# A change to a kernel

A Trainium2 kernel in raw Bass. Each change is traced through the code before it is run; then its result is given, and at the end why.

## The inputs

From the reference program:

~~~python
D_MODEL = 2048
BATCH = 1
SEQ = 256
DEPTH = 1
M_HEADS = 4
M_HEAD_DIM = 256
M_WIDTH = M_HEADS * M_HEAD_DIM
M_CHUNK = 64
M_CONV = 4
A_HEADS = 8
A_HEAD_DIM = 128
A_WIDTH = A_HEADS * A_HEAD_DIM
MOBA_BLOCK = 256
MOBA_TOPK = 3
Q_CHUNK = 16
REL_BUCKETS = 32
REL_MAX_DIST = 128
N_GROUPS = 4
EXP_PER_GROUP = 8
N_EXPERTS = N_GROUPS * EXP_PER_GROUP
TOP_K_IN_GROUP = 2
D_FF_EXPERT = 256
N_BRANCH = 2
RMS_EPS = 1e-6
LN_EPS = 1e-5
IN_COLS = 4 * M_WIDTH + 2 * M_HEADS + 3 * A_WIDTH + N_BRANCH * D_MODEL
kernel_name = 'hybrid_mlstm_moba_hmoe'
_drawn_inputs = setup_inputs
def setup_inputs(seed: int = 0) -> dict:
    key = jax.random.key(seed)
    ks = jax.random.split(key, 20)
    f32 = jnp.float32
    def nrm(k, shape, scale):
        return jax.random.normal(k, shape, f32) * scale
    i_bias = nrm(ks[4], (DEPTH, M_HEADS), 0.1)
    f_bias = jnp.linspace(3.0, 6.0, M_HEADS, dtype=f32)[None, :] + nrm(ks[5], (DEPTH, M_HEADS), 0.1)
    return {
        'x': nrm(ks[0], (BATCH, SEQ, D_MODEL), 1.0),
        'norm1_g': 1.0 + nrm(ks[1], (DEPTH, D_MODEL), 0.02),
        'w_in': nrm(ks[2], (DEPTH, D_MODEL, IN_COLS), D_MODEL ** -0.5),
        'conv_w': nrm(ks[3], (DEPTH, M_CONV, 2 * M_WIDTH), M_CONV ** -0.5),
        'if_bias': jnp.concatenate([i_bias, f_bias], axis=-1),
        'mnorm_g': 1.0 + nrm(ks[6], (DEPTH, M_WIDTH), 0.02),
        'w_branch_m': nrm(ks[7], (DEPTH, M_WIDTH, D_MODEL), M_WIDTH ** -0.5),
        'w_branch_a': nrm(ks[8], (DEPTH, A_WIDTH, D_MODEL), A_WIDTH ** -0.5),
        'w_out': nrm(ks[9], (DEPTH, D_MODEL, D_MODEL), D_MODEL ** -0.5),
        'rel_bias': nrm(ks[10], (REL_BUCKETS, A_HEADS), 0.5),
        'norm2_g': 1.0 + nrm(ks[11], (DEPTH, D_MODEL), 0.02),
        'w_grp': nrm(ks[12], (DEPTH, D_MODEL, N_GROUPS), D_MODEL ** -0.5),
        'b_grp': nrm(ks[13], (DEPTH, N_GROUPS), 0.01),
        'w_exp': nrm(ks[14], (DEPTH, D_MODEL, N_EXPERTS), D_MODEL ** -0.5),
        'b_exp': nrm(ks[15], (DEPTH, N_EXPERTS), 0.01),
        'w1': nrm(ks[16], (DEPTH, N_EXPERTS, D_MODEL, D_FF_EXPERT), D_MODEL ** -0.5),
        'w3': nrm(ks[17], (DEPTH, N_EXPERTS, D_MODEL, D_FF_EXPERT), D_MODEL ** -0.5),
        'w2': nrm(ks[18], (DEPTH, N_EXPERTS, D_FF_EXPERT, D_MODEL), D_FF_EXPERT ** -0.5),
        'final_g': 1.0 + nrm(ks[19], (D_MODEL,), 0.02),
    }
def setup_inputs(seed=0):
    import zlib
    import numpy as np
    out = dict(_drawn_inputs(seed))
    spreads = {}
    factors = {'mnorm_g': 3.285, 'b_grp': 4.928, 'b_exp': 11.581, 'final_g': 8.509, 'norm2_g': 2.76}
    for name, (base, spread) in spreads.items():
        noise = np.random.default_rng([zlib.crc32(name.encode()), seed]).standard_normal(out[name].shape)
        drawn = base * np.exp(spread * noise) if base else spread * noise
        out[name] = __import__('jax').numpy.asarray(drawn.astype(out[name].dtype))
    for name, factor in factors.items():
        out[name] = (out[name] * factor).astype(out[name].dtype)
    return out
~~~

## The kernel

This version passes the check below. Parts that the changes do not touch are left out, as marked.

~~~python
from contextlib import ExitStack, contextmanager
import numpy as np
import concourse.bass as bass
from concourse import mybir
F32 = mybir.dt.float32
F32R = mybir.dt.float32r
I32 = mybir.dt.int32
ALU = mybir.AluOpType
ACT = mybir.ActivationFunctionType
AX = mybir.AxisListType
ds = bass.ds
P = 128
T = 256
TT = T // P
D = 2048
DC = D // P
# ... lines 17 to 56 left out
SLOTS = 64
PAIRS = 2 * T
CHUNKS = T // SLOTS
GROUPS_OUT = TT * D // 512
# ... lines 61 to 78 left out
class Steps:
    def __init__(self, eng, sem):
        self.eng, self.sem, self.n, self.loops = eng, sem, 0, []
    def done(self, ins):
        ins.then_inc(self.sem, 1)
# ... lines 84 to 87 left out
        self.eng.wait_ge(self.sem, value)
# ... lines 89 to 98 left out
def layer(nc, x, norm1_g, w_in, conv_w, if_bias, mnorm_g, w_branch_m, w_branch_a, w_out, rel_bias,
          norm2_g, w_grp, b_grp, w_exp, b_exp, w1, w3, w2, final_g, onehot, out):
    ctx = ExitStack()
    with ctx:
# ... lines 103 to 110 left out
        def sem(name):
            return ctx.enter_context(nc.semaphore(name))
        KB = 1024
        AT_TOK = place["at"]
# ... lines 115 to 118 left out
        AT_QK = AT_GATES + 32 * KB
# ... lines 120 to 139 left out
        fin_g = sb("fin_g", [P, D], at=AT_TOK + 32 * KB)
# ... lines 141 to 145 left out
        before = sb("before", [P, P])
# ... lines 147 to 229 left out
        xe = [sb("xe_a", [P, DC, SLOTS], at=AT_QK), sb("xe_b", [P, DC, SLOTS], at=AT_QK + 4 * KB)]
# ... lines 231 to 250 left out
        x_loaded = [sem("x_loaded_0"), sem("x_loaded_1")]
        par_loaded, late_loaded = sem("par_loaded"), sem("late_params_loaded")
        ident_ready, consts = sem("ident_ready"), sem("consts_ready")
        raw_loaded = [sem(f"raw_loaded{i}") for i in range(RAW)]
        rounded, split, used, acc_free = sem("rounded"), sem("split"), sem("used"), sem("acc_free")
        dve_s, pool_s = sem("dve_step"), sem("pool_step")
        squares, normed, turned, hi_ready, bank_free, first_rounded = (sem(n) for n in (
            "squares", "normed", "turned", "hi_ready", "bank_free", "first_weights_half_rounded"))
        param_turned, param_ready, wif_hi, wif_ready = (sem(n) for n in (
            "param_turned", "param_ready", "wif_hi", "wif_ready"))
        rev_summed, rev_ready, rev_stored, flip_loaded = (sem(n) for n in (
            "rev_summed", "rev_ready", "rev_stored", "bias_loaded"))
        conv_ready, conv_sig, first_tap, silu_done = (sem(n) for n in (
            "conv_ready", "conv_sigmoid", "first_tap", "silu_done"))
        if_products, if_copied, if_summed, absf_ready, expf_ready, onef_ready, lnf_ready, ls_ready, cum_summed, aa_ready = (
 sem(n) for n in ("if_products", "if_copied", "if_summed", "absf_ready", "expf_ready", "onef_ready", "lnf_ready",
                             "ls_ready", "cum_summed", "aa_ready"))
        aa_stored, aa_loaded, negM_ready, max_stored, max_loaded, mt_ready, expm_ready = (
            sem(n) for n in ("aa_stored", "aa_rows_loaded", "negM_ready", "max_stored", "max_rows_loaded", "mt_ready",
                             "expm_ready"))
        o_ready, staged = sem("o_sigmoid_ready"), sem("staged")
        logits, scores, decay_arg, decay_exp = (sem(n) for n in (
            "logits_summed", "scores_summed", "decay_arg", "decay_exp"))
        negmax, prob_exp, prob_ready, scored_ready = (sem(n) for n in (
            "negmax_ready", "prob_exp", "prob_ready", "scored_ready"))
        prob_turned, num_summed, probT_ready, hm_ready, ha_summed, hm_turned, br_hi, br_lo = (
            sem(n) for n in ("prob_turned", "num_summed", "probT_ready", "hm_ready", "ha_summed",
                             "hm_turned", "branch_hi", "branch_lo"))
        root_go, root_done, gate_sig, y_sum, y_hi, y_ready = (sem(n) for n in (
            "root_go", "root_done", "gate_sigmoid", "y_sum", "y_hi", "y_ready"))
        x2_loaded, x2_ready, moe_par, iotas = (sem(n) for n in (
            "x2_loaded", "x2_ready", "expert_params_loaded", "iotas_ready"))
        squares2, x2_turned, x2T_ready, routed, wrt_ready = (sem(n) for n in (
            "squares2", "x2_turned", "x2T_ready", "router_summed", "router_weights_ready"))
        x2hi_ready, x2lo_ready = sem("x2hi_ready"), sem("x2lo_ready")
        lg_summed, lg_ready = sem("logits_by_expert_summed"), sem("logits_by_expert_copied")
        gexp_go, gexp_done, mk_ready, rank_summed, sel_ready, xg_summed, xg_act, xg_dve, tab_ready = (
            sem(n) for n in ("group_exp_go", "group_exp_done", "chosen_ready", "rank_summed",
                             "selection_ready", "gathered", "gathered_even", "gathered_odd",
                             "table_ready"))
        w13_loaded = [[sem(f"{w}_loaded_{h}") for h in ("first", "second")] for w in ("w1", "w3")]
        w2_loaded = [sem(f"w2_loaded{slot}") for slot in range(2)]
        w2_last = [sem(f"w2_last_piece{n}_loaded") for n in range(4)]
        w2_fourteenth = [sem(f"w2_pair14_piece{n}_loaded") for n in range(4)]
        xe_ready, h_parts, sg_ready, hid_ready, hid_turned, hidT_ready, y_summed, ys_ready = (
            sem(n) for n in ("xe_ready", "hidden_parts", "hidden_sigmoid", "hid_ready", "hid_turned",
                             "hidT_ready", "ye_summed", "ye_ready"))
        first_quarter = sem("first_quarter_of_w1_used")
        tile_summed, tile_added, tile_turned, tile_copied = (sem(n) for n in (
            "last_unit_first_tile_summed", "last_unit_first_tile_added", "last_unit_tile_turned", "last_unit_tile_copied"))
        rms_diag_ready, rms_summed, rank_read, x2_whole, x2_final, sel_first, w3_last = (sem(n) for n in (
            "rms_diag_ready", "rms_row_summed", "ranks_and_rms_row_read", "x2_whole", "x2_final", "first_choice_marked",
            "w3_last_quarter_loaded"))
        mix_ready, mix_turned, slots_ready, scattered, added, ys_rounded = (sem(n) for n in (
            "mix_ready", "mix_turned", "slots_ready", "scattered", "added", "ye_rounded"))
        fing_loaded, squares3, squares_total, out_stored, x2g_ready = (sem(n) for n in (
            "final_g_loaded", "squares3", "squares_total", "out_stored", "x2g_ready"))
        out_left = [sem("out_left_0"), sem("out_left_1")]
        out_right = [sem("out_right_0"), sem("out_right_1")]
        dve_x = sem("dve_expert_step")
        win_v = w_in.rearrange("(h k p) n -> p h k n", h=2, p=P)
        wout_v = w_out.rearrange("(h k p) n -> p h k n", h=2, p=P)
        wbm_v = w_branch_m.rearrange("(k p) n -> p k n", p=P)
        wba_v = w_branch_a.rearrange("(k p) n -> p k n", p=P)
        x_v = x.rearrange("(t p) d -> p t d", p=P)
        out_v = out.rearrange("(t p) d -> p t d", p=P)
        w1_v = w1.rearrange("e (p c) f -> p e c f", c=DC)
        w3_v = w3.rearrange("e (p c) f -> p e c f", c=DC)
        w2_v = w2.rearrange("e (p j) n -> p e j n", p=P)
        def group_place(g):
            return g % 4 // 2, g // 4 * 2 + g % 2
        def halves_sum(bank):
            return bank.rearrange("p (a n) -> p n a", a=2)
# ... lines 324 to 330 stand in the diff
        LATE_BANKS = (6, 7, 3, 4, 6, 7, 5, 6)
        PER_BANK = DC // N_BANKS
        def gathered_slots(half):
            return slice(half * T, (half + 1) * T)
        def bank_chunks(j):
            return slice(j * PER_BANK, (j + 1) * PER_BANK)
        def as_chunks(unit):
            return unit.rearrange("p t (q c) -> p t c q", c=DC)
        def by_unit(part, n):
            return part[:].rearrange("p t (c q) -> p t c q", c=DC)[:, :, :, ds(n * (UNIT // DC), UNIT // DC)]
        def residual(i, u):
            return x_unit[:, ds((i % 2) * 2 + u, 1)].rearrange("p a t n -> p (a t) n")
        def columns(x, t, n):
            return x[:, t].rearrange("p (c q) -> p c q", c=DC)[:, :, n * (512 // DC):(n + 1) * (512 // DC)]
        def columns_now(bank):
            return ps[:, bank].rearrange("p (q c) -> p c q", c=DC)
        def by_most(eng, experts):
            eng.wait_ge(tab_ready, 1)
            most = eng.value_load(most_i[0:1, 0:1], min_val=0, max_val=T)
            with eng.If(most < SLOTS + 1):
                experts(1)
            with eng.Else():
                experts(CHUNKS)
            eng.end_ifs()
        @contextmanager
        def passes(eng, chunks, steps=None, per=0):
            if chunks == 1:
                yield 0
            elif steps is None:
                with eng.Fori(0, chunks) as c:
                    yield c
            else:
                with steps.loop(0, chunks, per) as c:
                    yield c
        block = ctx.enter_context(nc.Block())
        @block.sync
        def _(sp):
# ... lines 368 to 373 left out
            def pair(col, half):
                for q in range(PAIR_HALVES):
                    load(q, win_v[:, q % 2, :, ds(col + (q // 2) * UNIT, UNIT)],
                         None if half is None else half + q)
            def pairs(start, units, col, unit):
                with sp.Fori(start, units // 2) as i:
                    pair(i * (2 * UNIT) + col, i * PAIR_HALVES + 2 * unit)
            pair(COL_QK, None)
            sp.dma_start(wif_raw[:], w_in[:, COL_IF:COL_QA].rearrange("(k p) n -> p k n", p=P)).then_inc(late_loaded, 16)
            sp.dma_start(ifb[:], if_bias.partition_broadcast(P)).then_inc(late_loaded, 16)
# ... lines 384 to 418 left out
            def load_steps(b, e, w, first, end, loaded):
                sp.dma_start(w13[b][:, w, first:end], (w1_v, w3_v)[w][:, e, first:end]).then_inc(loaded, 16)
# ... lines 421 to 436 left out
            def experts(chunks):
# ... lines 438 to 460 left out
                for n in range(4):
                    sp.wait_ge(y_summed, 4 * (chunks - 1) + n + 2)
                    cols = slice(n * 512, (n + 1) * 512)
                    for b in range(2):
                        sp.dma_start(w2s[0][b][:, :, cols], w2_v[:, 4 + b, :, cols]).then_inc(w2_loaded[0], 16)
                for i in range(2, HALF_LEAD - 1):
                    next_hidden(i)
                    next_rows(i + 1, (i + 1) % 2)
                next_hidden(HALF_LEAD - 1)
                for i in range(HALF_LEAD, NO_LEAD):
                    rows_free(i)
                    load_rows(i % 2, 0, i * 2)
                    next_hidden(i)
                    load_rows(i % 2, 1, i * 2 + 1)
                with sp.Fori(NO_LEAD // 2, N_PAIRS // 2 - 1) as j:
                    for n in range(2):
                        next_hidden(j * 2 + n)
                        next_rows(j * 2 + n, n)
                for part in range(PARTS):
                    parts_done(LAST - 1, part)
                    for b in range(2):
                        load_part(b, 2 * (LAST - 1) + b, part)
                rows_free(LAST - 1)
                load_rows_in_columns(0, LAST - 1, w2_fourteenth)
                for part in range(PARTS - 1):
                    parts_done(LAST, part)
                    for b in range(2):
                        load_part(b, 2 * LAST + b, part)
                parts_done(LAST, PARTS - 1)
                for first, loaded in ((DC // 2, w13_loaded[1][1]), (DC * 3 // 4, w3_last)):
                    for b in range(2):
                        load_steps(b, 2 * LAST + b, 1, first, first + DC // 4, loaded)
                rows_free(LAST)
                load_rows_in_columns(1, LAST, w2_last)
                load_final_g(chunks)
            def load_rows_in_columns(slot, i, loaded):
                for n in range(4):
                    cols = slice(n * 512, (n + 1) * 512)
                    for b in range(2):
# ... lines 500 to 506 stand in the diff
                                                (1, 2, 4, out_right[1], 2), (0, 2, 4, out_right[0], 2)):
                cols = slice(first * quarter, end * quarter)
                sp.wait_ge(ready, count)
                sp.dma_start(out_v[:, t, cols], fin[:, t, cols]).then_inc(out_stored, 16)
            sp.wait_ge(out_stored, 16 * 5)
        @block.gpsimd
        def _(pool):
            steps = Steps(pool, pool_s)
            for primed in (silu_done, hm_turned, ha_summed, br_lo, y_sum, y_ready, x2_ready, h_parts,
                           mix_turned, hid_turned, hid_ready, hidT_ready, slots_ready, y_summed, ys_ready, scattered, added):
                pool.sem_inc(primed, 1)
            steps.done(pool.memset(ident[:], 0.0))
            pool.affine_select(out=ident[:], in_=ident[:], compare_op=ALU.not_equal, fill=1.0, base=0,
                               pattern=[[-1, P]], channel_multiplier=1).then_inc(ident_ready, 1)
            for m in (before, mask_ts, mask_st):
                last = pool.memset(m[:], 0.0)
            pool.memset(upto[:], 1.0)
            pool.memset(power[:], -0.5)
            steps.done(pool.memset(ones[:], 1.0))
            def choose(m, keep, fill, base, pattern, mult):
                return pool.affine_select(out=m[:], in_=m[:], compare_op=keep, fill=fill, base=base,
                                          pattern=pattern, channel_multiplier=mult)
            choose(upto, ALU.is_ge, 0.0, 0, [[1, P]], -1)
            choose(before, ALU.is_ge, 1.0, 0, [[-1, P]], 1)
            choose(mask_ts, ALU.is_ge, MASKED, 0, [[-1, P]], 1)
            choose(mask_st, ALU.is_ge, MASKED, 0, [[1, P]], -1).then_inc(consts, 1)
            def root(col, n, turn):
                pool.wait_ge(root_go, turn)
                pool.tensor_tensor(stat[:, col:col + n], stat[:, col:col + n], power[:, 0:n], ALU.pow).then_inc(root_done, 1)
            for t in range(TT):
                root(2 + t, 1, t + 1)
            pool.wait_ge(acc_free, UNIT_VO)
            pool.memset(vm_now[:, :, M_DIM:], 1.0)
            with steps.loop(0, M_HEADS, 1) as i:
                pool.wait_ge(hm_turned, i + 1)
                pool.wait_ge(ha_summed, i * 2 + 1)
                pool.tensor_copy(qk_now[:, 0:4], qk[:, ds(i * 4, 4)])
                steps.done(pool.tensor_copy(qk_now[:, 4:8], qk[:, ds(i * 4 + 16, 4)]))
                q_now = qk_now[:, 4:8].rearrange("p (a k) t -> p a k t", k=2)[:, :, 0]
                pool.wait_ge(acc_free, UNIT_VA)
                pool.tensor_copy(vm_now[:, :, 0:M_DIM], tok[:, 0, :, ds(i * M_DIM, M_DIM)])
                pool.tensor_scalar(q_now, q_now, float(A_DIM) ** -0.5, None, ALU.mult)
                pool.wait_ge(acc_free, UNIT_GATES)
                pool.tensor_copy(va_now[:], tok[:, 2, :, ds(i * 2 * A_DIM, 2 * A_DIM)]).then_inc(staged, 1)
                root(36, 2, i + 3)
            pool.wait_ge(x2_ready, UNITS_OUT + 1)
            pool.iota(iota_e[:], pattern=[[1, EXPERTS]], base=-SLOTS, channel_multiplier=0,
                      allow_small_or_imprecise_dtypes=True)
            pool.iota(iota_s[:], pattern=[[1, PAIRS]], base=0, channel_multiplier=0,
                      allow_small_or_imprecise_dtypes=True).then_inc(iotas, 1)
            root(22, TT, M_HEADS + 3)
# ... lines 558 to 565 stand in the diff
            root(42, TT, M_HEADS + 4)
        @block.scalar
        def _(act):
            act.dma_start(param_rows[G1_ROW:CONV_ROW], norm1_g.rearrange("(r c) -> r c", c=P)).then_inc(par_loaded, 16)
            act.dma_start(param_rows[CONV_ROW:MN_ROW], conv_w.rearrange("j (r c) -> (j r) c", c=P)).then_inc(par_loaded, 16)
            act.dma_start(param_rows[MN_ROW:G2_ROW], mnorm_g.rearrange("(r c) -> r c", c=P)).then_inc(par_loaded, 16)
            act.dma_start(param_rows[G2_ROW:PARAM_ROWS], norm2_g.rearrange("(r c) -> r c", c=P)).then_inc(par_loaded, 16)
            for t in range(TT):
                act.wait_ge(x_loaded[t], 16)
                act.activation(xsq[:, t, 0:D // 2], xin[:, t, 0:D // 2], ACT.Square,
                               accum_out=stat[:, t:t + 1]).then_inc(squares, 1)
            def round_half(q, turn, half):
                act.wait_ge(raw_loaded[q % RAW], turn)
                if half is not None:
                    act.wait_ge(used, half - 1)
                act.activation(wsplit[:, q % 2, :, 0], wraw[:, q % RAW], ACT.Copy).then_inc(rounded, 1)
            def round_ahead(u, unit, i, last=False):
                for q in (2 * u + 2, 2 * u + 3):
                    round_half(q, i * 16 + (16 * (unit // 2 + q // RAW) + 16),
                               i * PAIR_HALVES + (2 * unit + q))
            for g in range(DC // 2):
                if g == 0:
                    act.wait_ge(raw_loaded[0], 16)
                    act.activation(wsplit[:, 0, 0:HALF_K // 2, 0], wraw[:, 0, 0:HALF_K // 2], ACT.Copy).then_inc(first_rounded, 1)
                    act.activation(wsplit[:, 0, HALF_K // 2:, 0], wraw[:, 0, HALF_K // 2:], ACT.Copy).then_inc(rounded, 1)
                    act.wait_ge(param_ready, 1)
                elif g == DC // 4:
                    round_half(1, 16, None)
                act.wait_ge(turned, g + 1)
                for c in range(2):
                    act.activation(act_split[:, 2 * g + c, 0], ps[:, g, c * T:(c + 1) * T], ACT.Copy,
                                   scale=params[:, G1_ROW + 2 * g + c:G1_ROW + 2 * g + c + 1]).then_inc(hi_ready, 1)
            def round_one(unit, q, i):
                round_half(q, i * 16 + (16 * (unit // 2 + q // RAW) + 16), i * PAIR_HALVES + (2 * unit + q))
            def conv_sigmoid(u, n):
                act.wait_ge(conv_ready, n + 1)
# ... lines 602 to 710 left out
            act.dma_start(brt[:, 0:GROUPS], b_grp.partition_broadcast(P)).then_inc(moe_par, 16)
            act.dma_start(brt[:, GROUPS:], b_exp.partition_broadcast(P)).then_inc(moe_par, 16)
# ... lines 713 to 771 left out
            def turn_hidden(s):
# ... lines 773 to 775 left out
                act.wait_ge(scattered, s * GROUPS_OUT + 1)
# ... lines 777 to 779 left out
                               ACT.Copy).then_inc(ys_rounded, 1)
            def experts(chunks):
                act.activation(spare[:], ident[:, 0:1], ACT.Sigmoid)
                if chunks > 1:
                    gathered(1, (0, 2, 4, 6))
                else:
                    gathered(1, (0,))
                    silu(0)
                    gathered(1, (2, 4, 6))
                    turn_hidden(0)
                act.wait_ge(x2_whole, 3)
                if chunks == 1:
                    ys_round(0, 0, 2)
                    ys_round(0, 2, 4)
                with act.Fori(0 if chunks > 1 else 1, N_PAIRS if chunks > 1 else LAST) as i:
                    with passes(act, chunks) as c:
                        s = i * chunks + c
                        silu(s)
                        turn_hidden(s)
                        ys_round(s, 0, 2)
                        ys_round(s, 2, 4)
                if chunks == 1:
                    silu(LAST)
                    turn_hidden(LAST)
                    for n in range(4):
                        ys_round(LAST, n, n + 1)
                        if n == 2:
                            final_squares((1,))
                    final_squares((2, 3))
                else:
                    final_squares((1, 2, 3))
            def final_squares(groups):
                for g in groups:
                    t, n = tail_groups[g]
                    cols = slice(n * 512, (n + 1) * 512)
                    act.wait_ge(x2_final, g + 1)
# ... lines 816 to 822 stand in the diff
            def scaled(t, cols):
                return act.activation(fin[:, t, cols], x2g[:, t, cols], ACT.Copy, scale=stat[:, 42 + t:43 + t])
            scaled(0, slice(0, D // 2)).then_inc(out_left[0], 1)
            scaled(0, slice(D // 2, D * 3 // 4)).then_inc(out_right[0], 1)
        @block.tensor
        def _(pe):
            pe.wait_ge(ident_ready, 1)
            for n in range(WARM):
                pe.matmul(ps[:, 6, 0:P], ident[:], ident[:], start=True, stop=True)
            def turn_pair(t, g):
                for c in range(2):
                    last = pe.matmul(ps[:, g, c * T + t * P:c * T + (t + 1) * P],
                                     xin[:, t, (2 * g + c) * P:(2 * g + c + 1) * P], diag[:, t], start=True, stop=True)
                return last
            pe.wait_ge(x_loaded[0], 16)
            pe.wait_ge(normed, 1)
            for g in range(DC // 2):
                turn_pair(0, g)
            pe.wait_ge(par_loaded, 16 * 4)
            pe.transpose(ps[:, 7, P:P + PARAM_ROWS], param_rows[:], ident[0:PARAM_ROWS, 0:PARAM_ROWS]).then_inc(param_turned, 1)
            pe.wait_ge(x_loaded[1], 16)
            pe.wait_ge(normed, 2)
            for g in range(DC // 2):
                if g == DC // 2 - 1:
                    pe.wait_ge(param_ready, 1)
                turn_pair(1, g).then_inc(turned, 1)
            def channel_half(banks, q, first, last_half, chunk_ready=None):
                w = wsplit[:, q % 2]
                for b in range(2):
                    for two in range(0, HALF_K, 2):
                        for k in (two, two + 1):
                            if chunk_ready:
                                chunk_ready(b, k)
                            pe.matmul(banks[b], w[:, k, 0, b * P:(b + 1) * P], act_of(q, k), start=first and k == 0,
                                      stop=False)
                        for k in (two, two + 1):
# ... lines 859 to 1129 left out
            def hidden(i, s, operands, between=((), (), (), ())):
                first = operands[1] is xe_first
                if not first:
                    pe.wait_ge(xe_ready, s * 2 + 2)
                pe.wait_ge(hid_ready, s + 1)
                for part in range(PARTS):
                    w, h = divmod(part, 2)
                    if first and part < 2:
                        pe.wait_ge(xg_act, (EARLY, DC)[part] // 4)
                        pe.wait_ge(xg_dve, (EARLY, DC)[part] // 4)
                        pe.wait_ge(xe_ready, part + 1)
                    second_halves = {0: 32, LAST - 1: 96, LAST: 128}.get(i, 64) if isinstance(i, int) else 64
                    quarters = 32 if w == 0 and not (isinstance(i, int) and i == 0) else 0
                    pe.wait_ge(w13_loaded[w][h], second_halves if h else i * 32 + (32 + quarters))
                    for k in range(h * PART_K, (h + 1) * PART_K):
                        if isinstance(i, int) and i == LAST and w == 1 and k == DC * 3 // 4:
                            pe.wait_ge(w3_last, 32)
                        for b in range(2):
                            last = pe.matmul(ps[b * SLOTS:(b + 1) * SLOTS, 2 * w, 0:FF], operands[b][:, k], w13[b][:, w, k],
                                             start=k == 0, stop=k == DC - 1)
                        if isinstance(i, int) and i == 0 and part == 0 and k == DC // 4 - 1:
                            last.then_inc(first_quarter, 1)
                    last.then_inc(h_parts, 1)
                    if part == 0:
                        if first:
                            pe.wait_ge(xg_act, N_BANKS // 2)
                        turn_mix(s)
                    for more in between[part]:
                        more()
            def turn(s):
                pe.wait_ge(hid_ready, s + 2)
                pe.wait_ge(hidT_ready, s + 1)
                pe.wait_ge(slots_ready, s + 2)
                for f in range(FC):
                    last = pe.transpose(ps[:, 1, f * P:(f + 1) * P], hid[:, f * P:(f + 1) * P], ident[:])
                last.then_inc(hid_turned, 1)
# ... lines 1166 to 1186 left out
            def scatter(s, half, groups):
                for g in groups:
                    if g % 4 == 0:
                        pe.wait_ge(ys_ready, s * 2 + (g // 4 + 2))
                    pe.wait_ge(added, s * GROUPS_OUT + max(1, g))
                    scatter_group(6 + g % 2, half, *group_place(g)).then_inc(scattered, 1)
            def experts(chunks):
                if chunks > 1:
                    def pair_in_chunks(i, load_no, slot, pieces=None):
                        with pe.Fori(0, chunks) as c:
                            s = i * chunks + c
                            hidden(i, s, xe)
                            turn(s)
                            rows(load_no, s, slot, pieces=pieces)
                            scatter(s, 0, range(GROUPS_OUT))
                    gather_late(range(N_BANKS))
                    pair_in_chunks(0, 0, 0)
                    with pe.Fori(0, N_PAIRS // 2 - 2) as j:
                        pair_in_chunks(j * 2 + 1, j, 1)
                        pair_in_chunks(j * 2 + 2, j + 1, 0)
                    pair_in_chunks(LAST - 2, N_PAIRS // 2 - 2, 1)
                    pair_in_chunks(LAST - 1, None, 0, w2_fourteenth)
                    pair_in_chunks(LAST, None, 1, w2_last)
                    return
                hidden(0, 0, (xg[:, :, 0:SLOTS], xe_first), [[lambda js=js: gather_late(js)] for js in ((0, 1), (2, 3), (4, 5), (6,))])
                turn(0)
                gather_late((7,))
                pe.wait_ge(xg_act, N_BANKS)
                rows(0, 0, 0)
                def hidden_and_scatter(i, half):
                    hidden(i, i, xe, [[lambda groups=groups: scatter(i - 1, half, groups)]
                                      for groups in ((0, 1), (2, 3), (), (4, 5))])
                    turn(i)
                    scatter(i - 1, half, (6, 7))
                with pe.Fori(0, N_PAIRS // 2 - 2) as j:
                    hidden_and_scatter(j * 2 + 1, 0)
                    rows(j, j * 2 + 1, 1)
                    hidden_and_scatter(j * 2 + 2, 1)
                    rows(j + 1, j * 2 + 2, 0)
                hidden_and_scatter(LAST - 2, 0)
# ... lines 1227 to 1233 stand in the diff
                        if g < 4:
                            pe.wait_ge(added, LAST * GROUPS_OUT + 1)
                        else:
                            pe.wait_ge(x2_final, g - 3)
                        scatter_group(tail_banks[g % 4], 1, *tail_groups[g]).then_inc(scattered, 1)
                rows(None, LAST, 1, (0, 1), w2_last)
                tail_scatter((0, 1), 1)
                rows(None, LAST, 1, (2, 3), w2_last)
                tail_scatter((2, 3), 2)
                tail_scatter((4, 5), 3)
                tail_scatter((6, 7), 4)
            by_most(pe, experts)
        @block.vector
        def _(dve):
            steps = Steps(dve, dve_s)
            def split_half(q, half_no):
                dve.wait_ge(rounded, half_no + 1)
                dve.tensor_tensor(wsplit[:, q % 2, :, 1], wraw[:, q % RAW], wsplit[:, q % 2, :, 0].bitcast(F32),
                                  ALU.subtract).then_inc(split, 1)
            def split_one(unit, q, i):
                split_half(q, i * PAIR_HALVES + (2 * unit + q))
            def sum_halves(outs, banks):
                for o, bank in zip(outs, banks):
                    last = dve.tensor_reduce(o, halves_sum(bank), AX.X, ALU.add)
                last.then_inc(acc_free, 1)
            def rms(col, out_col, n, turn):
                dve.tensor_scalar(stat[:, out_col:out_col + n], stat[:, col:col + n], 1.0 / D, RMS_EPS,
                                  ALU.mult, ALU.add).then_inc(root_go, 1)
                dve.wait_ge(root_done, turn)
            dve.memset(rev[:, 0:P], MASKED)
            dve.memset(pre[:, :, 0:CONV - 1], 0.0)
            def right_squares(t):
                dve.wait_ge(x_loaded[t], 16)
                steps.done(dve.scalar_tensor_tensor(xsq[:, t, D // 2:], xin[:, t, D // 2:], 1.0, xin[:, t, D // 2:],
                                                    ALU.mult, ALU.mult, accum_out=stat[:, 4 + t:5 + t]))
# ... lines 1269 to 1674 left out
            def make_x2(first, end):
                dve.wait_ge(xg_summed, N_BANKS + end // PER_BANK)
                cols = slice(first * P, end * P)
                dve.tensor_tensor(x2[:, :, cols], x2hi[:, :, cols].bitcast(F32), x2lo[:, :, cols].bitcast(F32),
# ... lines 1679 to 1683 left out
            def copy_tokens(starts_at, s):
                dve.wait_ge(h_parts, s * PARTS + 1)
                for b, at in enumerate(starts_at):
                    dve.tensor_copy(xe[b][:], xg[:, :, ds(at, SLOTS)]).then_inc(xe_ready, 1)
# ... lines 1688 to 1697 left out
            def slots(s, half, free_at=None):
                dve.wait_ge(mix_turned, s + 2)
                if free_at is not None:
                    dve.wait_ge(scattered, free_at)
                turned_mix = ps[:, 1, FC * P:(FC + TT) * P]
                dve.tensor_reduce(slot_w[:], turned_mix, AX.X, ALU.max)
                dve.tensor_scalar(slot_of[:, half], turned_mix, 0.0, None, ALU.is_gt)
                steps_x.done(dve.scalar_tensor_tensor(sg[:], turned_mix, 0.0, rms_row[:], ALU.is_gt, ALU.mult,
                                                      accum_out=slot_rms[:, 0:1]))
                dve.tensor_tensor(slot_both[:], slot_rms[:], slot_w[:], ALU.mult).then_inc(slots_ready, 1)
            def gate(s):
                dve.wait_ge(sg_ready, s + 1)
                dve.wait_ge(slots_ready, s + 2)
                steps_x.done(dve.scalar_tensor_tensor(sg[:], ps[:, 0, 0:FF], slot_rms[:, 0:1], sg[:], ALU.mult, ALU.mult))
            def up(s):
                dve.wait_ge(h_parts, s * PARTS + (PARTS + 1))
                dve.wait_ge(hid_turned, s + 1)
                dve.scalar_tensor_tensor(hid[:].rearrange("p (j q) -> p q j", j=FC),
                                         ps[:, 2, 0:FF].rearrange("p (q j) -> p q j", j=FC), slot_both[:, 0:1],
                                         sg[:].rearrange("p (q j) -> p q j", j=FC), ALU.mult, ALU.mult).then_inc(hid_ready, 1)
# ... lines 1718 to 1722 left out
            def ys_split(s):
                for h in range(2):
                    ys_split_part(s * 2 + (h + 1), 2 * h, 2 * h + 2)
            def add(s, groups):
                for g in groups:
                    dve.wait_ge(scattered, s * GROUPS_OUT + (g + 2))
                    dve.wait_ge(added, s * GROUPS_OUT + 1)
                    t, n = group_place(g)
                    cols = columns(x2, t, n)
                    dve.tensor_tensor(cols, cols, columns_now(6 + g % 2), ALU.add).then_inc(added, 1)
            def columns_of_x3(t, n):
                return x3[:, t, n * 512:(n + 1) * 512].rearrange("p (q c) -> p c q", c=DC)
            def tail_add(groups):
                for g in groups:
                    dve.wait_ge(scattered, LAST * GROUPS_OUT + (g + 2))
                    dve.wait_ge(added, LAST * GROUPS_OUT + 1)
# ... lines 1739 to 1741 left out
            def final_squares(groups):
                for g in groups:
                    t, n = tail_groups[g]
                    cols = slice(n * 512, (n + 1) * 512)
                    dve.wait_ge(x2_final, g + 1)
                    dve.scalar_tensor_tensor(fin[:, t, cols], x3[:, t, cols], 1.0, x3[:, t, cols], ALU.mult, ALU.mult,
                                             accum_out=sq2[:, t, n:n + 1]).then_inc(squares3, 1)
            late_chunks = ((0, 8), (8, 12), (12, DC))
            def experts(chunks):
                steps_x.n = 0
                if chunks > 1:
# ... lines 1753 to 1758 left out
                    with steps_x.loop(0, N_PAIRS, 2 * chunks) as i:
                        with steps_x.loop(0, chunks, 2) as c:
# ... lines 1761 to 1763 left out
                            slots(s, 0, s * GROUPS_OUT + 1)
                            gate(s)
                            up(s)
                            ys_split(s)
                            add(s, range(GROUPS_OUT))
                    dve.wait_ge(added, N_PAIRS * chunks * GROUPS_OUT + 1)
                    for t, n in tail_groups:
                        dve.tensor_copy(columns_of_x3(t, n), columns(x2, t, n)).then_inc(x2_final, 1)
                    final_squares(DVE_SQUARES)
                    return
                second, = starts_of(0, 0, (1,))
                early_evicted(EARLY)
                dve.tensor_copy(xe_first[:, 0:EARLY], xg[:, 0:EARLY, ds(second, SLOTS)]).then_inc(xe_ready, 1)
                gathered(0, (5, 7))
                early_evicted(DC)
                dve.tensor_copy(xe_first[:, EARLY:], xg[:, EARLY:, ds(second, SLOTS)]).then_inc(xe_ready, 1)
                make_mix(0, 0, 0)
                gathered(1, (1,))
                slots(0, 0)
                gathered(1, (3,))
                gate(0)
                make_x2(*late_chunks[0])
                gathered(1, (5,))
                make_x2(*late_chunks[1])
                up(0)
                starts_at = starts_of(1, 0)
                gathered(1, (7,))
                make_x2(*late_chunks[2])
                all_gathered()
                copy_tokens(starts_at, 1)
                make_mix(1, 0, 1)
                def pair(i, half):
                    ys_split(i - 1)
                    slots(i, half, (i - 1) * GROUPS_OUT + 1)
                    add(i - 1, (0, 1, 2, 3))
                    gate(i)
                    up(i)
                    add(i - 1, (4, 5, 6, 7))
                with steps_x.loop(0, N_PAIRS // 2 - 1, 4) as j:
                    for n in (1, 2):
                        i = j * 2 + n
# ... lines 1805 to 1811 stand in the diff
                final_squares(DVE_SQUARES[:1])
                ys_split_part(LAST * 2 + 3, 2, 3)
# ... lines 1814 to 1827 stand in the diff
                dve.tensor_scalar(fin[:, 1, cols], x2g[:, 1, cols], stat[:, 43:44], None, ALU.mult).then_inc(out_left[1], 1)
            dve.wait_ge(x2_final, GROUPS_OUT)
            for t, n in ((1, 2), (1, 3), (0, 3)):
                cols = slice(n * 512, (n + 1) * 512)
                dve.scalar_tensor_tensor(fin[:, t, cols], x3[:, t, cols], stat[:, 42 + t:43 + t], fin_g[:, cols],
                                         ALU.mult, ALU.mult).then_inc(out_right[t], 1)
_INS = ["x", "norm1_g", "w_in", "conv_w", "if_bias", "mnorm_g", "w_branch_m", "w_branch_a", "w_out", "rel_bias",
        "norm2_g", "w_grp", "b_grp", "w_exp", "b_exp", "w1", "w3", "w2", "final_g"]
def kernel(**inputs):
    import numpy as _np
    import concourse.bacc as _bacc
    from concourse import mybir as _mybir
    from concourse.bass_utils import run_bass_kernel_spmd as _run
    nc = _bacc.Bacc("TRN2", target_bir_lowering=False, num_devices=1, dynamic_dma_scratch_size=1024)
    arrays, args = {}, []
    for name in _INS + ["onehot"]:
        a = _np.ascontiguousarray(bucket_onehot() if name == "onehot" else inputs[name])
        if name not in ("rel_bias", "final_g", "onehot"):
            a = a.reshape(a.shape[1:])
        arrays[f"in_{name}_dram"] = a
        args.append(nc.dram_tensor(f"in_{name}_dram", a.shape, _mybir.dt.from_np(a.dtype), kind="ExternalInput").ap())
    args.append(nc.dram_tensor("out_0_dram", (T, D), F32, kind="ExternalOutput").ap())
    layer(nc, *args)
    r = _run(nc, [arrays], core_ids=[0])
    return r.results[0]["out_0_dram"].reshape(1, T, D)
~~~

## The check

Each version is built for the chip and then run in the instruction-level simulator with its race detector on. The run must end, and the outputs must be finite and agree with the reference within bounds. A version can fail by a data race, a semaphore race, a deadlock, NaN or inf, wrong values, a read of memory that it has not written, or a refusal by the build. The simulator fills memory that was never written with NaN and refuses most reads of bytes that still belong to an earlier tile. The race detector takes semaphore waits and drains, with what follows from them, as order. Queue order serves between TensorE's matmuls and transposes, except in the row-tile case below; on another engine it does not order a compute instruction's write after an earlier compute instruction's read, whatever the distance. It also counts as data races, when nothing orders them, two engines on one PSUM bank and 32-partition quadrant, reads included; two matmuls from different row tiles of one tiling mode into one bank and quadrant; and two Pool instructions in which different Q7 cores both read or both write the same 16 partitions, the cores being counted from each operand's start partition. A wait on an engine's compute instruction covers its earlier compute instructions. Most reads of SBUF or PSUM bytes last written under another tensor's name are refused, padding included.

## Change 1, to the kernel above

~~~diff
--- before.py
+++ after.py
@@ -324,7 +324,7 @@
         tail_groups = [(0, 0), (1, 0), (0, 1), (1, 1), (0, 2), (1, 2), (0, 3), (1, 3)]
         tail_banks = (6, 7, 0, 1)
         LAST_COLUMNS = 5
-        DVE_SQUARES = (0, 7)
+        DVE_SQUARES = (0,)
         LAST = N_PAIRS - 1
         N_BANKS = 8
         EARLY_BANKS = (4, 5, 6, 0, 1, 7, 3, 2)
@@ -500,7 +500,9 @@
                         sp.dma_start(w2s[slot][b][:, :, cols], w2_v[:, 2 * i + b, :, cols]).then_inc(loaded[n], 16)
             def load_final_g(chunks):
                 sp.wait_ge(xe_ready, EXPERTS * chunks)
-                sp.dma_start(fin_g[:], final_g.partition_broadcast(P)).then_inc(fing_loaded, 16)
+                for n in range(4):
+                    cols = slice(n * 512, (n + 1) * 512)
+                    sp.dma_start(fin_g[:, cols], final_g[cols].partition_broadcast(P)).then_inc(fing_loaded, 16)
             by_most(sp, experts)
             quarter = D // 4
             for t, first, end, ready, count in ((1, 0, 1, out_left[1], 1), (1, 1, 2, out_left[1], 2), (0, 0, 2, out_left[0], 1),
@@ -558,8 +560,8 @@
             pool.wait_ge(routed, 1)
             pool.iota(iota_c[:], pattern=[[SLOTS, CHUNKS], [1, SLOTS]], base=0,
                       channel_multiplier=0, allow_small_or_imprecise_dtypes=True).then_inc(iotas, 1)
-            pool.wait_ge(fing_loaded, 16)
             for g, (t, n) in enumerate(tail_groups[:LAST_COLUMNS]):
+                pool.wait_ge(fing_loaded, 16 * (n + 1))
                 pool.wait_ge(x2_final, g + 1)
                 cols = slice(n * 512, (n + 1) * 512)
                 pool.tensor_tensor(x2g[:, t, cols], x3[:, t, cols], fin_g[:, cols], ALU.mult).then_inc(x2g_ready, 1)
@@ -816,7 +818,7 @@
                     act.activation(fin[:, t, cols], x3[:, t, cols], ACT.Square,
                                    accum_out=sq2[:, t, n:n + 1]).then_inc(squares3, 1)
             by_most(act, experts)
-            final_squares((4, 5, 6))
+            final_squares((4, 5, 6, 7))
             act.wait_ge(root_done, M_HEADS + 4)
             act.wait_ge(x2g_ready, LAST_COLUMNS)
             act.wait_ge(squares3, GROUPS_OUT)
@@ -1227,7 +1229,10 @@
                 rows(N_PAIRS // 2 - 2, LAST - 2, 1)
                 hidden_and_scatter(LAST - 1, 1)
                 rows(None, LAST - 1, 0, pieces=w2_fourteenth)
-                hidden_and_scatter(LAST, 0)
+                scatter(LAST - 1, 0, (0, 1))
+                hidden(LAST, LAST, xe, [[lambda groups=groups: scatter(LAST - 1, 0, groups)]
+                                        for groups in ((2, 3), (4, 5), (), (6, 7))])
+                turn(LAST)
                 def tail_scatter(groups, ys_parts):
                     pe.wait_ge(ys_ready, LAST * 2 + 1 + ys_parts)
                     for g in groups:
@@ -1805,7 +1810,14 @@
                         pair(i, n % 2)
                         copy_tokens(starts_of(i + 1, 0), i + 1)
                         make_mix(i + 1, 0, i + 1)
-                pair(LAST, 1)
+                ys_split(LAST - 1)
+                add(LAST - 1, (0, 1))
+                slots(LAST, 1, (LAST - 1) * GROUPS_OUT + 1)
+                add(LAST - 1, (2, 3))
+                gate(LAST)
+                add(LAST - 1, (4, 5))
+                up(LAST)
+                add(LAST - 1, (6, 7))
                 ys_split_part(LAST * 2 + 1, 0, 1)
                 ys_split_part(LAST * 2 + 2, 1, 2)
                 tail_add((0, 1))
@@ -1814,14 +1826,13 @@
                 tail_add((2,))
                 ys_split_part(LAST * 2 + 4, 3, 4)
                 tail_add((3, 4, 5, 6, 7))
-                final_squares(DVE_SQUARES[1:])
             gathered(0, (1, 3))
             by_most(dve, experts)
             dve.wait_ge(squares3, GROUPS_OUT)
             steps_f = Steps(dve, squares_total)
             steps_f.done(dve.tensor_reduce(stat[:, 40:42], sq2[:, :, 0:4], AX.X, ALU.add))
             rms(40, 42, TT, M_HEADS + 4)
-            dve.wait_ge(fing_loaded, 16)
+            dve.wait_ge(fing_loaded, 16 * 4)
             dve.wait_ge(x2g_ready, LAST_COLUMNS)
             for n in range(2):
                 cols = slice(n * 512, (n + 1) * 512)
~~~

### Trace

1. The hunks, in order.
   - `DVE_SQUARES` drops group 7, tile (1,3). It concerns `fin`, `sq2` and `squares3`.
   - `load_final_g` replaces one DMA with four column pieces of 512, all incrementing `fing_loaded` by 16.
   - Pool replaces `wait_ge(fing_loaded, 16)` with `16 * (n + 1)` inside its five-group loop.
   - ScalarE's last `final_squares` gains group 7.
   - PE spreads the scatter of LAST-1 differently around `hidden(LAST)`: (0,1) in front, then (2,3), (4,5), (), (6,7). PSUM banks 6 and 7.
   - VectorE unrolls `pair(LAST, 1)` with adds in pairs.
   - VectorE drops `final_squares(DVE_SQUARES[1:])`, and its wait on `fing_loaded` becomes 64.

2. Count of squares. Does `squares3` still reach `GROUPS_OUT` = 2*2048/512 = 8? VectorE gives group 0, which is one. In the one-chunk path ScalarE gives (1,), then (2,3), then (4,5,6,7), which is seven. In the chunked path it gives (1,2,3) and then (4,5,6,7), also seven. The total is 8 in both. For group 7 ScalarE waits on `x2_final` >= 8, which is the eighth tile of x3. The result goes into `fin[:, 1, 1536:2048]` and `sq2[:, 1, 3:4]`. VectorE later overwrites that part of `fin` and reads `sq2` only after `dve.wait_ge(squares3, GROUPS_OUT)`, so both accesses are ordered.

3. Operand legality and ranges of the pieces. `cols` is 0:512, 512:1024, 1024:1536 and 1536:2048. `final_g[cols]` is a contiguous one-dimensional slice broadcast to 128 partitions, and the destination `fin_g[:, cols]` has the same 512 columns. Each is a plain SP DMA of the same dtype. The four pieces cover the 2048 columns once. The start wait `xe_ready` >= EXPERTS*chunks is unchanged, so reuse of the bytes at `AT_TOK + 32 * KB` is guarded exactly where the single load was.

4. PE against VectorE at the last pair. Let s = LAST-1 and B = 8*s. Both `scattered` and `added` are primed with 1.
   - PE scatters g=0 and g=1, each waiting `added` >= B+1. That is the state after all adds of s-1. `ys_ready` >= 2s+2 comes from VectorE's `ys_split(LAST - 1)`, which now stands first, as it did in `pair`.
   - VectorE adds g=0 at `scattered` >= B+2 and g=1 at B+3. `added` becomes B+3.
   - PE runs part 0 and `turn_mix`, then scatters g=2 (wait B+2) and g=3 (wait B+3). Both are met.
   - VectorE `slots(LAST, 1, B+1)` needs `mix_turned` >= LAST+2, which comes from `turn_mix` after part 0. Nothing in front of that waits on `slots`.
   - VectorE adds g=2 and 3, and `added` becomes B+5. PE after part 1 scatters g=4 (wait B+4) and g=5 (wait B+5). Both are met.
   - `gate(LAST)` needs the sigmoid from the finished w1 parts, which precede those scatters. Then g=4 and 5 are added, giving B+7.
   - PE runs parts 2 and 3, then scatters g=6 (wait B+6) and g=7 (wait B+7). Both are satisfied by adds in front of `up`.
   - `up(LAST)` needs `h_parts` >= 4*LAST+5, all four parts, and these are in front of g=6. PE's `turn` then waits on `hid_ready` >= LAST+2 from `up`. No cycle appears.

5. Banks 6 and 7 in that order. Could PE write a bank that VectorE is reading? g=2 reuses bank 6 and waits for the add of g=0 (B+2). g=3 reuses bank 7 and waits for the add of g=1 (B+3). The later groups follow the same rule, `max(1, g)`. The scatter takes half 0 while `slots(LAST, 1)` writes `slot_of` half 1. The tail waits `added` >= LAST*8+1, which is B+9, all eight adds. These orders close.

6. The new DMA semaphore. The issuing lines are four consecutive `sp.dma_start(...).then_inc(fing_loaded, 16)` with no wait between them, so all four can be in flight. Pool's waits for (0,0), (1,0), (0,1), (1,1), (0,2) are 16, 16, 32, 32, 48. The final possible value is 64. Does the value 16 identify piece 0? The Trainium skill's DMA page says that a DMA's increment is made up of separate arrivals from up to 16 engines which finish independently, and that two in-flight DMAs sharing one semaphore can let a threshold pass before the first has landed. It asks for one semaphore per in-flight slot.

7. A concrete run tests whether anything closes it. Suppose fifteen engines have posted +1 for piece 0 and one of them has already posted +1 for piece 1. The semaphore reads 16, and Pool passes the wait for n=0. Piece 0's sixteenth engine has not landed its partitions, yet `pool.tensor_tensor(x2g[:, 0, 0:512], x3..., fin_g[:, 0:512], ALU.mult)` reads them. The same applies at 32 and 48. Could `x2_final` close it? It counts tiles of x3 copied by VectorE and carries nothing about these DMAs. It follows `xe_ready`, but so does the issue of the loads. SP queue order does not help either, since that page says completion is not FIFO per issuing engine.

8. Comparison with other loads. `w2_last` and `w2_fourteenth` each have four semaphores, one per column piece, and `w3_last` is separate from `w13_loaded[1][1]`. A shared semaphore is harmless where the wait takes the full total, as with `par_loaded` at 64. VectorE's new wait `16 * 4` is such a total and is sound. Pool's three thresholds below 64 are not. The old version had one DMA and one threshold of 16, so the ambiguity is new.

9. Weighing. The counts, the bank order, the reordered tail and the squares hold. The remaining fault is that Pool's waits of 16, 32 and 48 on `fing_loaded` can be met by increments of different outstanding DMAs. It is there in both chunk paths on every schedule, since no wait separates the four loads. The same hole would also permit a read of `fin_g` before it is written, but the ambiguous wait comes first. The forecast is that the race detector reports a semaphore race on `fing_loaded`.

Verdict before the run: it fails with a semaphore race (chance of passing: 6 in 100).

### Result

The version failed with a semaphore race.

~~~text
SemaphoreRace: Pool (I-1033) waits for semaphore $237 final_g_loaded >= 16, which can be met by SP (I-704) (incremented it to 16) and also by SP (I-707) (incremented it to 64): on hardware the wait may pass after either.
~~~

## Trying a fix

Steps 6 and 7 found it: Pool's `final_g_loaded >= 16` can be met by SP I-704 or by I-707, two of four loads in flight on one semaphore. The repair gives each piece its own semaphore; Pool waits per piece and VectorE for all four.

~~~diff
--- before.py
+++ after.py
@@ -304,6 +304,7 @@
         mix_ready, mix_turned, slots_ready, scattered, added, ys_rounded = (sem(n) for n in (
             "mix_ready", "mix_turned", "slots_ready", "scattered", "added", "ye_rounded"))
-        fing_loaded, squares3, squares_total, out_stored, x2g_ready = (sem(n) for n in (
-            "final_g_loaded", "squares3", "squares_total", "out_stored", "x2g_ready"))
+        fing_loaded = [sem(f"final_g_piece{n}_loaded") for n in range(4)]
+        squares3, squares_total, out_stored, x2g_ready = (sem(n) for n in (
+            "squares3", "squares_total", "out_stored", "x2g_ready"))
         out_left = [sem("out_left_0"), sem("out_left_1")]
         out_right = [sem("out_right_0"), sem("out_right_1")]
@@ -503,5 +504,5 @@
                 for n in range(4):
                     cols = slice(n * 512, (n + 1) * 512)
-                    sp.dma_start(fin_g[:, cols], final_g[cols].partition_broadcast(P)).then_inc(fing_loaded, 16)
+                    sp.dma_start(fin_g[:, cols], final_g[cols].partition_broadcast(P)).then_inc(fing_loaded[n], 16)
             by_most(sp, experts)
             quarter = D // 4
@@ -562,5 +563,5 @@
                       channel_multiplier=0, allow_small_or_imprecise_dtypes=True).then_inc(iotas, 1)
             for g, (t, n) in enumerate(tail_groups[:LAST_COLUMNS]):
-                pool.wait_ge(fing_loaded, 16 * (n + 1))
+                pool.wait_ge(fing_loaded[n], 16)
                 pool.wait_ge(x2_final, g + 1)
                 cols = slice(n * 512, (n + 1) * 512)
@@ -1833,5 +1834,6 @@
             steps_f.done(dve.tensor_reduce(stat[:, 40:42], sq2[:, :, 0:4], AX.X, ALU.add))
             rms(40, 42, TT, M_HEADS + 4)
-            dve.wait_ge(fing_loaded, 16 * 4)
+            for piece in fing_loaded:
+                dve.wait_ge(piece, 16)
             dve.wait_ge(x2g_ready, LAST_COLUMNS)
             for n in range(2):
~~~

Each semaphore now has one load and one possible value, 16, so Pool's wait for column piece n covers exactly the bytes it reads, and VectorE waits for all four in either branch. The new risk is three more semaphores: the message numbers this one 237 and nine printed ones follow, so 256 should suffice if hidden allocations are few. The reordered last pair could still hide a fault, but steps 2, 4 and 5 hold. Chance of passing: 87 in 100.

The patched version passed the check.

The run confirms that the semaphore race is gone and that three more semaphores fit; the patched version was not run on a chip. The patch cures the fault: Pool can still start on a column piece before the later pieces have landed, and all four loads may overlap, so nothing of the change is given up. The new waits were tested only together, and no other printed place needs the same mending.

## Why change 1 failed

The rule is the one that step 6 takes from the Trainium skill's DMA page: when two DMAs in flight share one semaphore, a threshold below their full total can pass before the first has landed. Before the change a single load of `fin_g` used the semaphore, so 16 was both its full count and the final total. A chip could be harmed too: Pool could multiply by parts of `fin_g[:, cols]` that have not landed. No run printed here shows that harm.

The trace in hindsight. The forecast was right. Steps 6 and 7 decided it, and step 8 rightly set apart the wait for the full 64, which only the complete set can meet. Recounted: ScalarE's squares are 1 + 2 + 4 = 7 and VectorE's 1, total 8; `added` runs B+1, B+3, B+5, B+7, B+9. The patched version keeps the reordered scatters and adds and the moved square, so the path that the check took, one-chunk or chunked, shows no fault there. `turn_mix`, `ys_split_part` (which `ys_split` calls) and part of `tail_add` stand in left-out lines, so steps 4 and 5 leaned on their names and on the old order.

To carry over. When several DMAs that can be in flight together share a semaphore, such as the pieces of one split load, check whether any consumer waits for less than their full total; such a partial count does not identify one of them.
